# A change to a kernel

A Trainium2 kernel in raw Bass. Each change is traced through the code before it is run; then its result is given, and at the end why.

## The inputs

From the reference program:

~~~python
D_MODEL = 1024
BATCH = 1
SEQ = 512
DEPTH = 2
DEC_BATCH = 1
DEC_SEQ = 32
PAST_LEN = 256
CHUNK = 64
N_A_LAYERS = DEPTH // 2
N_B_LAYERS = DEPTH - N_A_LAYERS
CONV_CH = D_MODEL
CONV_WIDTH = 31
N_HEADS = 16
QK_NOPE = 64
QK_ROPE = 32
V_HEAD = 64
KV_LORA = 256
Q_LORA = 512
ROPE_THETA = 10000.0
QBLOCK = 128
NORM_EPS = 1e-6
ATTN_SCALE = 1.0 / math.sqrt(QK_NOPE + QK_ROPE)
kernel_name = 'yoco_conformer_conv_mla_stream_step'
_drawn_inputs = setup_inputs
def setup_inputs(seed: int = 0) -> dict:
    key = jax.random.key(seed)
    ks = jax.random.split(key, 24)
    f32 = jnp.float32
    nrm = lambda k, shape, fan: jax.random.normal(k, shape, f32) * (fan ** -0.5)
    gain = lambda k, shape: 1.0 + 0.05 * jax.random.normal(k, shape, f32)
    small = lambda k, shape: 0.02 * jax.random.normal(k, shape, f32)
    return {
        'x_prompt': jax.random.normal(ks[0], (BATCH, SEQ, D_MODEL), f32),
        'x_sample': jax.random.normal(ks[1], (DEC_BATCH, DEC_SEQ, D_MODEL), f32),
        'state_conv': jax.random.normal(ks[2], (N_A_LAYERS, DEC_BATCH, CONV_WIDTH - 1, CONV_CH), f32),
        'cache_kv_latent': jax.random.normal(ks[3], (DEC_BATCH, PAST_LEN, KV_LORA), f32),
        'cache_k_rope': jax.random.normal(ks[4], (DEC_BATCH, PAST_LEN, QK_ROPE), f32),
        'g_pre': gain(ks[5], (DEPTH, D_MODEL)),
        'g_post': gain(ks[6], (DEPTH, D_MODEL)),
        'w_a_in': nrm(ks[7], (N_A_LAYERS, D_MODEL, 3 * CONV_CH), D_MODEL),
        'w_a_dw': nrm(ks[8], (N_A_LAYERS, CONV_WIDTH, CONV_CH), CONV_WIDTH),
        'b_a_dw': small(ks[9], (N_A_LAYERS, CONV_CH)),
        'g_a_ln': gain(ks[10], (N_A_LAYERS, CONV_CH)),
        'b_a_ln': small(ks[11], (N_A_LAYERS, CONV_CH)),
        'w_a_out': nrm(ks[12], (N_A_LAYERS, CONV_CH, D_MODEL), CONV_CH),
        'g_kv_in': gain(ks[13], (D_MODEL,)),
        'w_kv_a': nrm(ks[14], (D_MODEL, KV_LORA + QK_ROPE), D_MODEL),
        'g_kv_a': gain(ks[15], (KV_LORA,)),
        'w_kv_b': nrm(ks[16], (KV_LORA, N_HEADS * (QK_NOPE + V_HEAD)), KV_LORA),
        'w_b_in': nrm(ks[17], (N_B_LAYERS, D_MODEL, Q_LORA + N_HEADS * V_HEAD), D_MODEL),
        'g_q_a': gain(ks[18], (N_B_LAYERS, Q_LORA)),
        'w_q_b': nrm(ks[19], (N_B_LAYERS, Q_LORA, N_HEADS * (QK_NOPE + QK_ROPE)), Q_LORA),
        'w_b_out': nrm(ks[20], (N_B_LAYERS, N_HEADS * V_HEAD, D_MODEL), N_HEADS * V_HEAD),
    }
def setup_inputs(seed=0):
    import zlib
    import numpy as np
    out = dict(_drawn_inputs(seed))
    spreads = {}
    factors = {}
    for name, (base, spread) in spreads.items():
        noise = np.random.default_rng([zlib.crc32(name.encode()), seed]).standard_normal(out[name].shape)
        drawn = base * np.exp(spread * noise) if base else spread * noise
        out[name] = __import__('jax').numpy.asarray(drawn.astype(out[name].dtype))
    for name, factor in factors.items():
        out[name] = (out[name] * factor).astype(out[name].dtype)
    return out
~~~

## The kernel

This version passes the check below. Parts that the changes do not touch are left out, as marked.

~~~python
from contextlib import ExitStack
import concourse.bass as bass
from concourse import mybir
F32 = mybir.dt.float32
F32R = mybir.dt.float32r
BF16 = mybir.dt.bfloat16
ALU = mybir.AluOpType
ACT = mybir.ActivationFunctionType
AX_X = mybir.AxisListType.X
P = 128
D = 1024
KD = D // P
SEQ, DEC, PAST = 512, 32, 256
T = SEQ + DEC
HB = T // 2
NB = 2
# ... lines 17 to 20 left out
HEADS, NOPE, ROPE, VH = 16, 64, 32, 64
# ... lines 22 to 25 left out
WIDTH = 31
HIST = WIDTH - 1
VCOLS = HIST + SEQ + HIST + DEC
CCOLS = VCOLS - HIST
CHUNK = 64
EPS = 1e-6
SCALE = 1.0 / float(NOPE + ROPE) ** 0.5
NEG = -1e30
MROWS = SEQ // P
# ... lines 35 to 40 stand in the diff
def tap_split(j):
# ... lines 42 to 48 stand in the diff
U_AO = U_IN + 8 * KD
# ... lines 50 to 52 left out
U_G = U_Z + 2 * KD
# ... lines 54 to 61 stand in the diff
AO_AFTER = (4, 6, 8, 9, 10)
# ... lines 63 to 66 left out
ZTASK = TASKS3.index(("z", 0, 0))
# ... lines 68 to 74 stand in the diff
    eng = {"rope": "dve", "nope": "act", "k": ("act", "dve")[half], "v": ("dve", "act")[m % 2]}[kind]
# ... lines 76 to 80 left out
QTASKS = max(i for i, t in enumerate(GTASKS) if t[0] in ("rope", "nope")) + 1
# ... lines 82 to 122 left out
V_DW = 32
V_BDW = V_DW + 8 * WIDTH
V_GLN, V_BLN, V_KVIN = V_BDW + 8, V_BDW + 16, V_BDW + 24
# ... lines 126 to 142 left out
def build(nc, x_t, state_t, ckv_t, ckr_t, w_in, w_ao, w_kv, w_bi, w_qb, w_kb, w_bo, vecs_d, cc_d, ss_d, krs_d,
          y_out, conv_out, c_out, kr_out):
    ctx = ExitStack()
    with ctx:
        def sem(name):
            return ctx.enter_context(nc.semaphore(name))
        def keep(name, shape, dt=F32, side="left"):
            return ctx.enter_context(nc.sbuf_tensor(name, shape, dt, side=side))
# ... lines 151 to 153 left out
        xT = keep("xT", [P, KD, T])
        zs = keep("zs", [P, KD, T])
        rlow_hi = keep("rlow_hi", [P, 8, 512], F32R)
        rlow_lo = keep("rlow_lo", [P, 8, 512], F32R)
        stage = keep("stage", [P, STAGES, 512])
        cc = keep("cc", [P, T])
        ss = keep("ss", [P, T])
        kr = keep("kr", [P, KEYS])
# ... lines 162 to 167 stand in the diff
        negmax = keep("negmax", [P, 2, 2])
        rowmax = keep("rowmax", [P, 2, 2])
        rowsum = keep("rowsum", [P, 2, 2])
        rinv = keep("rinv", [P, 2, 2])
        sq = keep("sq", [P, 4, HB], F32, "right")
# ... lines 173 to 175 left out
        right, (y, v, sig, prod, part, ysums, state) = region(
            "right", ("y", [P, KD, T], F32), ("v", [P, 2, VCOLS], F32), ("sig", [P, T], F32),
            ("prod", [P, PRODS, CCOLS], F32), ("part", [P, 2, CCOLS], F32),
            ("ysums", [P, 2, T], F32), ("state", [P, KD, HIST], F32))
# ... lines 180 to 196 left out
        right, (fsq,) = region("right", ("fsq", [P, NB, 6, HB], F32))
# ... lines 198 to 204 left out
        eye = mean_b[:, 0:P]
        ps = ctx.enter_context(nc.psum_tensor("ps", [P, 8, 512], F32))
# ... lines 207 to 210 left out
        cache_in, c_stored = sem("cache_in"), sem("c_stored")
        stage_in = [sem(f"stage_in{i}") for i in range(STAGES)]
        conv_out_done, rope_moved, krows_in, outs_done = (
            sem("conv_out_done"), sem("rope_moved"), sem("krows_in"), sem("outs_done"))
        hi_done = sem("hi_done")
        xsq_done, uhi_done = sem("xsq_done"), sem("uhi_done")
        sqrt_done = sem("sqrt_done")
        sig_done, z_evac, prod_done, ysq_done, gate_done = (
# ... lines 219 to 230 stand in the diff
        tap_done, y_ready = sem("tap_done"), sem("y_ready")
        ln_norm, yz_full = sem("ln_norm"), sem("yz_full")
        h_done, xn_full, xn_lo_dve = sem("h_done"), sem("xn_full"), sem("xn_lo_dve")
        xsum_done, xsum1_done = sem("xsum_done"), sem("xsum1_done")
        osum_done, hsum_done, qsum_done, fsum_done = sem("osum_done"), sem("hsum_done"), sem("qsum_done"), sem("fsum_done")
        kr_done, c_full, qn_full = sem("kr_done"), sem("c_full"), sem("qn_full")
        g_evac_dve, rope_done, max_done, prob_done, pt_evac_dve, att_done = (
            sem("g_evac_dve"), sem("rope_done"), sem("max_done"), sem("prob_done"), sem("pt_evac_dve"), sem("att_done"))
        oo_lo, y_done = sem("oo_lo"), sem("y_done")
        pool_self, y_done_pool = sem("pool_self"), sem("y_done_pool")
# ... lines 241 to 248 stand in the diff
            sem("scores_done"), sem("pt_done"), sem("pv_done"), sem("f_done"), sem("fstat_done"))
        def blk(b):
            return slice(b * HB, (b + 1) * HB)
# ... lines 252 to 256 left out
            return ps[:, 2 * q + b, 512 - HB:512] if b == 0 else ps[:, 2 * q + b, 0:HB]
# ... lines 258 to 263 stand in the diff
            n = unit_cols(u)
# ... lines 265 to 331 left out
        def _(sp):
# ... lines 333 to 376 left out
            for g in range(NG):
# ... lines 378 to 383 left out
                if g:
                    first = U_G + GU * (g + 1)
# ... lines 386 to 399 left out
        def _(act):
            def load_table(func):
                nc.scalar.activation(warm[:], ones[0:1, 0:1], func)
            act.wait_ge(const_set, 1)
            load_table(ACT.Sqrt)
            def xsquare(n):
# ... lines 406 to 422 stand in the diff
            hi(act, 3)
            for n in range(2 * KD):
                b, k = divmod(n, KD)
                act.wait_ge(u_full, n + 1)
                nc.scalar.activation(act_hi[:, k, blk(b)], ps[:, 6 + n % 2, 0:HB], ACT.Copy).then_inc(uhi_done, 1)
                if n < 4:
# ... lines 429 to 436 stand in the diff
                if j >= 2:
                    act.wait_ge(fold_done, folds(max(1, j - 2)))
                nc.scalar.activation(sq[:, 2 * (j % 2):2 * (j % 2) + 2, :], two(y[:, j, :]), ACT.Square).then_inc(ysq_done, 1)
            def tap_product(j, i):
# ... lines 441 to 446 left out
                nc.scalar.activation(prod[:, i % PRODS, :], v[:, j % 2, w:w + CCOLS], ACT.Copy,
                                     scale=vecs[:, V_DW + WIDTH * j + w:V_DW + WIDTH * j + w + 1]).then_inc(prod_done, 1)
# ... lines 449 to 507 left out
            load_table(ACT.Sqrt)
            for i in range(4, KD - 1):
                hi(act, U_AO + i)
            act.wait_ge(fold_done, folds(KD - 3))
# ... lines 512 to 524 stand in the diff
                nc.scalar.activation(y[:, m, blk(b)], ps[:, n % 4, 0:HB], ACT.Square).then_inc(osq_done, 1)
                nc.scalar.activation(zs[:, m, blk(b)], ps[:, n % 4, 0:HB], ACT.Copy).then_inc(o_evac, 1)
            def split_yz(n):
                b, k = divmod(n, KD)
# ... lines 529 to 536 stand in the diff
            load_table(ACT.Silu)
            hi(act, U_AO + KD + AO_EARLY - 1)
            for n in range(2 * KD):
                b, k = divmod(n, KD)
                act.wait_ge(ln_norm, n + 1)
                if n >= 2:
                    act.wait_ge(yz_full, n - 1)
                nc.scalar.activation(silu_out(n), y[:, k, blk(b)], ACT.Silu, bias=vecs[:, V_BLN + k:V_BLN + k + 1],
                                     scale=vecs[:, V_GLN + k:V_GLN + k + 1]).then_inc(ln_silu, 1)
# ... lines 546 to 563 left out
            def evac_p(p):
                kind, m, b = TASKS3[p]
                src = ps[:, p % 4, 0:HB]
# ... lines 567 to 572 left out
                elif m < KL:
                    nc.scalar.activation(y[:, m, blk(b)], src, ACT.Square).then_inc(psq_done, 1)
                    nc.scalar.activation(cf[:, m, blk(b)], src, ACT.Copy).then_inc(p_evac, 1)
                else:
                    if b:
                        act.wait_ge(kr_done, 1)
                    nc.scalar.activation(kr_ps[:], ps[0:2 * ROPE, p % 4, 0:HB], ACT.Copy).then_inc(p_evac, 1)
# ... lines 580 to 593 stand in the diff
            evac_o(13)
# ... lines 595 to 597 left out
            evac_o(14)
# ... lines 599 to 605 stand in the diff
            evac_p(1)
# ... lines 607 to 611 left out
            for i in range(KD + 4, 2 * KD - 1):
# ... lines 613 to 619 stand in the diff
            evac_p(5)
# ... lines 621 to 623 left out
            for k in range(KL):
                nc.scalar.activation(c_hi[:, k, T:KEYS], cf[:, k, T:KEYS], ACT.Copy).then_inc(c_hi_done, 1)
# ... lines 626 to 706 left out
            def evac_f(n):
# ... lines 708 to 711 left out
                nc.scalar.activation(fsq[:, b, m if m < 6 else m - 4, :], ps[:, f_bank(n), 0:HB], ACT.Square).then_inc(fsq_done, 1)
                if n < F_EVACS:
                    nc.scalar.activation(zs[:, m, blk(b)], ps[:, f_bank(n), 0:HB], ACT.Copy,
                                         scale=vecs[:, V_POST1 + m:V_POST1 + m + 1]).then_inc(f_evac, 1)
            act.wait_ge(att_done, NITEM)
            for n in range(len(O_LATE)):
# ... lines 718 to 728 stand in the diff
            def link(ins):
                self_count[0] += 1
                ins.then_inc(dve_self, 1)
# ... lines 732 to 761 stand in the diff
                nc.vector.tensor_tensor(act_lo[:, k, blk(b)], ps[:, 6 + n % 2, 0:HB], act_hi[:, k, blk(b)].bitcast(F32),
                                        ALU.subtract).then_inc(u_lo, 1)
# ... lines 764 to 774 stand in the diff
                                               scalar=vecs[:, V_PRE0 + k:V_PRE0 + k + 1],
                                               in1=stat(N_IN + b), op0=ALU.mult, op1=ALU.mult).then_inc(u_full, 1)
# ... lines 777 to 794 left out
            for j in range(KD):
# ... lines 796 to 801 left out
                for w in range(taps):
# ... lines 803 to 807 left out
                    if w == 0:
                        ins = nc.vector.tensor_scalar(dst, src, tap, vecs[:, V_BDW + j:V_BDW + j + 1], ALU.mult, ALU.add)
                    elif w == 1:
                        ins = nc.vector.tensor_scalar(dst, src, tap, None, ALU.mult)
                    else:
                        dve.wait_ge(tap_done, taps_issued - 1)
                        ins = nc.vector.scalar_tensor_tensor(out=dst, in0=src, scalar=tap, in1=dst,
# ... lines 815 to 826 left out
                ins = finish(outs, acc[0], rest)
                if last:
                    ins.then_inc(tap_done, 1)
# ... lines 830 to 832 left out
                    nc.vector.tensor_tensor(y[:, j, 0:SEQ], outs[0], ps[:, 0, 0:SEQ], ALU.add)
# ... lines 834 to 850 stand in the diff
                dve.wait_ge(gate_done, k + 1)
# ... lines 852 to 869 stand in the diff
                def scale(m):
                    dve.wait_ge(evacuated, count)
                    if m >= 3:
                        dve.wait_ge(done, KD * b + m - 2)
                    return link(nc.vector.scalar_tensor_tensor(
                        out=ps[:, RES_BANKS[b][m % 3], 0:HB], in0=zs[:, m, blk(b)], scalar=vecs[:, gain + m:gain + m + 1],
                        in1=stat(N_O[b]), op0=ALU.mult, op1=ALU.mult))
# ... lines 877 to 884 left out
            def rotate_keys(b):
# ... lines 886 to 888 left out
                dst = kr[2 * ROPE:3 * ROPE, blk(b)]
# ... lines 890 to 907 left out
            for i in range(1, 4):
# ... lines 909 to 916 stand in the diff
# ... lines 917 to 922 left out
# ... lines 923 to 933 stand in the diff
# ... lines 934 to 959 left out
# ... lines 960 to 966 stand in the diff
            variance(N_Q, pair(6), QL)
            for k in range(KL):
# ... lines 969 to 975 stand in the diff
                nc.vector.scalar_tensor_tensor(out=qa[:, k, :], in0=qa[:, k, :], scalar=vecs[:, V_QA + k:V_QA + k + 1],
                                               in1=rstd_b[:], op0=ALU.mult, op1=ALU.mult).then_inc(qn_full, 1)
            def gevac(n):
# ... lines 979 to 982 left out
                bank = task_bank(n)
                dve.wait_ge(g_done, n + 1)
                if kind == "rope":
                    src = ps[:, bank, 0:HB]
# ... lines 987 to 992 left out
                    at = link(nc.vector.tensor_tensor(rope_a[64:128, 1, :], src[0:64], ss[0:64, blk(half)], ALU.mult))
# ... lines 994 to 1068 left out
            for n, (b, k) in enumerate(O_LATE):
# ... lines 1070 to 1072 left out
            for b, more, count in ((0, 2, 4), (1, 2, 8), (0, 4, 10), (0, 2, 12)):
# ... lines 1074 to 1086 stand in the diff
                        return out, link(nc.vector.scalar_tensor_tensor(
                            out=out, in0=out, scalar=vecs[:, V_POST1 + m:V_POST1 + m + 1], in1=rstd,
                            op0=ALU.mult, op1=ALU.mult))
# ... lines 1090 to 1092 left out
                    return out, link(nc.vector.tensor_tensor(out, zs[:, m, blk(b)], rstd, ALU.mult))
                following = scale(0)
                for i, m in enumerate(tiles):
                    part_of, at = following
# ... lines 1097 to 1101 left out
        def _(pool):
# ... lines 1103 to 1231 left out
            nc.gpsimd.memset(ident[:], 0.0).then_inc(pool_set, 1)
            pool.wait_ge(pool_set, 3)
            nc.gpsimd.affine_select(out=ident[:], in_=ident[:], compare_op=ALU.not_equal, fill=1.0, base=0,
                                    pattern=[[-1, P]], channel_multiplier=1).then_inc(pool_set, 1)
            for u in range(U_G + KD, UNITS):
                for k in O_EARLY_AT.get({U_BO + 4: 30, U_BO + 5: 31}.get(u), ()):
# ... lines 1238 to 1244 stand in the diff
                for i, m in enumerate(tiles):
                    nc.gpsimd.tensor_tensor(zs[:, m, blk(b)], zs[:, m, blk(b)], rstd_b[:, blk(b)],
                                            ALU.mult).then_inc(pool_self, 1)
                    if i:
                        before = tiles[i - 1]
                        pool.wait_ge(pool_self, base + i)
                        nc.gpsimd.tensor_tensor(xT[:, before, blk(b)], xT[:, before, blk(b)], zs[:, before, blk(b)],
                                                ALU.add).then_inc(y_done_pool, 1)
                pool.wait_ge(pool_self, base + len(tiles))
                nc.gpsimd.tensor_tensor(xT[:, tiles[-1], blk(b)], xT[:, tiles[-1], blk(b)], zs[:, tiles[-1], blk(b)],
# ... lines 1255 to 1269 stand in the diff
                pe.wait_ge(diag_done, PE_TAPS)
                for i in range(PE_TAPS):
                    w = LAST_DVE_TAPS + i
                    first, last = i == 0, i == PE_TAPS - 1
                    nc.tensor.matmul(ps[:, 0, 0:SEQ], diags[i], v[:, (KD - 1) % 2, w:w + SEQ], start=first, stop=last)
                    ins = nc.tensor.matmul(ps[:, 1, 0:DEC], diags[i], v[:, (KD - 1) % 2, w + SEQ + HIST:w + CCOLS],
                                           start=first, stop=last)
                ins.then_inc(ptap_done, 1)
            for j in range(KD):
                if j == 0:
                    for b in range(NB):
                        for k in range(KD):
                            if b == 0:
# ... lines 1283 to 1288 stand in the diff
                                           act_lo[:, k, blk(b)], k == 0, k == KD - 1)
                                if b and k == KD - 1:
                                    last.then_inc(mt_done, 1)
                for i in range(2 if j == 0 else 0, 3):
# ... lines 1293 to 1301 left out
                    for k in range(KD):
# ... lines 1303 to 1305 left out
                        for b in range(NB):
# ... lines 1307 to 1325 stand in the diff
                        ready(pe, units + k)
                    if fresh is not None:
# ... lines 1328 to 1335 stand in the diff
                    last = nc.tensor.matmul(ps[:, bank, 0:HB], ones[:], src[:, i, :], start=i == 0, stop=i == tiles - 1)
# ... lines 1337 to 1348 stand in the diff
                    if k == KD - 1:
                        last.then_inc(o_done, 1)
            for n in range(O_FIRST, 2 * KD):
                b, m = divmod(n, KD)
                if n >= 4:
                    pe.wait_ge(o_evac, n - 3)
# ... lines 1355 to 1361 stand in the diff
                    last = square_sums(4 + b, y[:, 0:KL, blk(b)], KL)
                last.then_inc(pstat_done, 1)
            def qstat():
                pe.wait_ge(qsum_done, 2)
                for b in range(NB):
                    last = square_sums(6 + b, y[:, KL:KL + 2, blk(b)])
                last.then_inc(pstat_done, 1)
            for p, (kind, m, b) in enumerate(TASKS3):
# ... lines 1370 to 1374 left out
                if kind == "kv" and m == KL:
# ... lines 1376 to 1378 left out
                    last.then_inc(p_done, 1)
# ... lines 1380 to 1386 stand in the diff
                if n:
                    pe.wait_ge(g_evac_act, evacs("act", n - 1))
                    pe.wait_ge(g_evac_dve, evacs("dve", n - 1))
            def gtask(n):
                g, i = divmod(n, NTASK)
                kind, m, half, _ = GTASKS[i]
                bank = task_bank(n)
# ... lines 1394 to 1494 left out
                last.then_inc(pv_done, 1)
# ... lines 1496 to 1501 stand in the diff
                               o_lo[:, k, blk(b)], k == 0, k == KD - 1)
# ... lines 1503 to 1511 left out
            for i in range(STEPS):
# ... lines 1513 to 1523 left out
                for n in tasks[1:]:
# ... lines 1525 to 1540 stand in the diff
                for n in range(2, 4):
# ... lines 1542 to 1549 left out
            for n in range(4, 2 * KD):
# ... lines 1551 to 1556 left out
                fproduct(n, range(KD)).then_inc(f_done, 1)
# ... lines 1558 to 1563 stand in the diff
    import numpy as np
# ... lines 1565 to 1570 left out
    def columns(a):
# ... lines 1572 to 1619 left out
~~~

## The check

Each version is built for the chip and then run in the instruction-level simulator with its race detector on. The run must end, and the outputs must be finite and agree with the reference within bounds. A version can fail by a data race, a semaphore race, a deadlock, NaN or inf, wrong values, a read of memory that it has not written, or a refusal by the build. The simulator fills memory that was never written with NaN and refuses most reads of bytes that still belong to an earlier tile.

## Change 1, to the kernel above

~~~diff
--- before.py
+++ after.py
@@ -35,6 +35,9 @@
 QK = NOPE + ROPE + MROWS
 STAGES = 5
 RING = 16
+TOKENS = ((0, 91), (91, 91), (182, 90))
+ROWS = TOKENS[0][1]
+SELS = 2 * len(TOKENS)
 POOL_TAPS = 7
 PADDS = POOL_TAPS - 1
 LAST_DVE_TAPS, PE_TAPS = 10, 13
@@ -42,7 +45,8 @@
     return (LAST_DVE_TAPS, LAST_DVE_TAPS + PE_TAPS) if j == KD - 1 else (WIDTH - POOL_TAPS, WIDTH - POOL_TAPS)
 PRODS = 4
 GLU_AHEAD = (0, 3, 6, 6, 6, 6, 15)
-YMEAN, YSQ = (7, 4), (0, 1)
+YSUMS = (7, 5)
+YMEAN = (4, 7)
 def folds(j):
     return 2 * j
 U_IN = 0
@@ -54,8 +58,8 @@
 GU = KQ + KL
 U_BO = U_G + NG * GU
 UNITS = U_BO + 2 * KD
-FINAL_DVE, FINAL_POOL = ((0, 1, 2, 3), (4, 5, 6, 7, 3)), ((4, 5, 6, 7), (0, 1, 2))
-Y_ORDER = ((0, 4, 1, 5, 2, 3, 6, 7), (4, 0, 5, 6, 1, 7, 3, 2))
+FINAL_DVE, FINAL_POOL = ((0, 1, 2, 3), (3, 4, 5, 6, 7)), ((4, 5, 6, 7), (0, 1, 2))
+Y_ORDER = ((0, 4, 1, 5, 2, 3, 6, 7), (3, 0, 4, 5, 1, 6, 7, 2))
 F_EVACS = 12
 FSTAT_SLOTS = {13: (0, 1, 4), 14: (5,), 15: (2,)}
 AO_EARLY = 3
@@ -68,7 +72,7 @@
 C_AT, Q_AT = 4, 6
 RES_BANKS = ((6, 7, 5), (6, 7, 4))
 LN_RSTD = 5
-SILU_BANKS = ((6, 3), (6, 7))
+SILU_BANKS = ((6, 3), (6, 4))
 O_FIRST = 3
 N_IN, N_LN, N_O, N_H, N_KV, N_Q, N_F = 0, 2, (4, 6), (5, 7), 8, 9, 10
 def group_task(kind, m, half=0):
@@ -162,6 +166,11 @@
         vecs = keep("vecs", [P, NVEC])
         ones = keep("ones", [P, P])
         warm = keep("warm", [1, 1])
+        sel = keep("sel", [P, 2 * SELS - 1])
+        tmean = keep("tmean", [P, NB, len(TOKENS)])
+        tsquare = keep("tsquare", [P, NB, len(TOKENS)])
+        tvar = keep("tvar", [P, N_F + NB, len(TOKENS)])
+        trstd = keep("trstd", [P, N_F + NB, len(TOKENS)])
         mean_b = keep("mean_b", [P, T])
         rstd_b = keep("rstd_b", [P, T])
         var_b = keep("var_b", [P, T])
@@ -219,12 +228,13 @@
             sem("sig_done"), sem("z_evac"), sem("prod_done"), sem("ysq_done"), sem("gate_done"))
         state_put, fold_done = sem("state_put"), sem("fold_done")
         diag_done = sem("diag_done")
-        ln_silu, yz_hi, msq_done = sem("ln_silu"), sem("yz_hi"), sem("msq_done")
+        ln_silu, yz_hi = sem("ln_silu"), sem("yz_hi")
         o_evac, osq_done, hsq_done, xn_hi = sem("o_evac"), sem("osq_done"), sem("hsq_done"), sem("xn_hi")
         p_evac, psq_done, c_hi_done, qn_hi_done = sem("p_evac"), sem("psq_done"), sem("c_hi_done"), sem("qn_hi_done")
         g_evac_act, exp_done, pt_evac_act = sem("g_evac_act"), sem("exp_done"), sem("pt_evac_act")
         oe_hi, oe_lo = sem("oe_hi"), sem("oe_lo")
         oo_hi, f_evac, fsq_done = sem("oo_hi"), sem("f_evac"), sem("fsq_done")
+        rstd_copied = sem("rstd_copied")
         const_set, dve_self, var_done, rstd_done = sem("const_set"), sem("dve_self"), sem("var_done"), sem("rstd_done")
         scaled = sem("scaled")
         u_full, u_lo = sem("u_full"), sem("u_lo")
@@ -241,8 +251,10 @@
         mask_set = sem("mask_set")
         pool_set, lo_done, v_done, padd_done = sem("pool_set"), sem("lo_done"), sem("v_done"), sem("padd_done")
         yz_lo, xn_lo, c_lo_done, qn_lo_done = sem("yz_lo"), sem("xn_lo"), sem("c_lo_done"), sem("qn_lo_done")
-        xstat_done, mt_done, ystat_done, ymean_done, o_done, ostat_done, hstat_done = (
-            sem("xstat_done"), sem("mt_done"), sem("ystat_done"), sem("ymean_done"), sem("o_done"), sem("ostat_done"), sem("hstat_done"))
+        xstat_done, mt_done, ystat_done, o_done, ostat_done, hstat_done = (
+            sem("xstat_done"), sem("mt_done"), sem("ystat_done"), sem("o_done"), sem("ostat_done"), sem("hstat_done"))
+        tmean_done, xrstd_put, ymean_put, yrstd_put, orstd_put, hrstd_put, frstd_put = (
+            sem("tmean_done"), sem("xrstd_put"), sem("ymean_put"), sem("yrstd_put"), sem("orstd_put"), sem("hrstd_put"), sem("frstd_put"))
         ptap_done = sem("ptap_done")
         p_done, pstat_done, g_done = sem("p_done"), sem("pstat_done"), sem("g_done")
         scores_done, pt_done, pv_done, f_done, fstat_done = (
@@ -258,6 +270,10 @@
         def silu_out(n):
             b, k = divmod(n, KD)
             return ps[:, SILU_BANKS[b][k % 2], 0:HB]
+        def one_at(c, n):
+            return sel[:, SELS - 1 - c:SELS - 1 - c + n]
+        def ymean(b):
+            return ps[:, YMEAN[b], 0:HB]
         def two(ap):
             return ap.rearrange("p (b t) -> p b t", b=NB)
         def slot(u):
@@ -406,17 +422,19 @@
                 b, i = divmod(n, KD // 2)
                 act.wait_ge(x_in[n // 2], 16)
                 nc.scalar.activation(y[:, 2 * i:2 * i + 2, blk(b)], xT[:, 2 * i:2 * i + 2, blk(b)], ACT.Square).then_inc(xsq_done, 1)
-            def sqrt_of(n, b=None):
-                s = slice(0, T) if b is None else blk(b)
+            def sqrt_of(n):
                 act.wait_ge(var_done, n + 1)
-                nc.scalar.activation(var_b[:, s], var_b[:, s], ACT.Sqrt).then_inc(sqrt_done, 1)
+                nc.scalar.activation(var_b[:], var_b[:], ACT.Sqrt).then_inc(sqrt_done, 1)
+            def token_sqrt(n):
+                act.wait_ge(var_done, n + 1)
+                nc.scalar.activation(tvar[0:ROWS, n, :], tvar[0:ROWS, n, :], ACT.Sqrt).then_inc(sqrt_done, 1)
             for n in range(4):
                 xsquare(n)
             hi(act, 0)
             hi(act, 1)
             xsquare(4)
             xsquare(5)
-            sqrt_of(N_IN, 0)
+            token_sqrt(N_IN)
             xsquare(6)
             xsquare(7)
             hi(act, 2)
@@ -429,8 +447,8 @@
                     hi(act, 4 + n)
                 if n >= KD:
                     hi(act, n)
-                if n == 6:
-                    sqrt_of(N_IN + 1, 1)
+                if n == 5:
+                    token_sqrt(N_IN + 1)
                     load_table(ACT.Sigmoid)
             def ysquare(j):
                 act.wait_ge(y_ready, j + 1)
@@ -512,13 +530,8 @@
             act.wait_ge(y_ready, KD)
             for b in range(NB):
                 nc.scalar.activation(sq[:, 2 + b, :], y[:, KD - 1, blk(b)], ACT.Square).then_inc(ysq_done, 1)
-            def mean_square(b):
-                act.wait_ge(ymean_done, b + 1)
-                nc.scalar.activation(rstd_b[:, blk(b)], ps[:, YMEAN[b], 0:HB], ACT.Square, scale=1.0 / D).then_inc(msq_done, 1)
-            mean_square(0)
             hi(act, U_AO + KD - 1)
             evac_z(KD - 1)
-            mean_square(1)
             def evac_o(n):
                 b, m = divmod(n, KD)
                 act.wait_ge(o_done, n + 1)
@@ -529,8 +542,7 @@
                 act.wait_ge(yz_full, n + 1)
                 nc.scalar.activation(act_hi[:, k, blk(b)], y[:, k, blk(b)], ACT.Copy).then_inc(yz_hi, 1)
             for b in range(NB):
-                act.wait_ge(var_done, N_LN + b + 1)
-                nc.scalar.activation(var_b[:, blk(b)], ps[:, YSQ[b], 0:HB], ACT.Sqrt).then_inc(sqrt_done, 1)
+                token_sqrt(N_LN + b)
                 if b == 0:
                     for i in range(AO_EARLY - 1):
                         hi(act, U_AO + KD + i)
@@ -580,14 +592,14 @@
             load_table(ACT.Sqrt)
             for n in range(4, 8):
                 evac_o(n)
-            sqrt_of(N_O[0], 0)
+            token_sqrt(N_O[0])
             for n, tiles in ((8, ()), (9, (0, 1, 2)), (10, (3, 4, 5, 6)), (11, (7,))):
                 evac_o(n)
                 for i in tiles:
                     hsquare(i)
             for u in range(U_KV, U_KV + 5):
                 hi(act, u)
-            sqrt_of(N_H[0], 0)
+            token_sqrt(N_H[0])
             evac_o(12)
             for u in range(U_KV + 5, U_KV + 7):
                 hi(act, u)
@@ -599,7 +611,7 @@
             evac_o(15)
             for u in range(U_Q, U_Q + 4):
                 hi(act, u)
-            sqrt_of(N_O[1], 1)
+            token_sqrt(N_O[1])
             evac_p(0)
             for u in range(U_Q + 4, U_Q + 6):
                 hi(act, u)
@@ -613,7 +625,7 @@
                 hsquare(i)
             evac_p(3)
             hsquare(2 * KD - 1)
-            sqrt_of(N_H[1], 1)
+            token_sqrt(N_H[1])
             evac_p(4)
             for i in range(KD, KD + 4):
                 xn_split(i)
@@ -718,11 +730,17 @@
                 oo_split(n)
             for i in range(KD):
                 hi(act, U_BO + KD + i)
+            def rstd_copy(b):
+                act.wait_ge(frstd_put, b + 1)
+                nc.scalar.activation(rstd_b[:, blk(b)], ps[:, 4 + b, 0:HB], ACT.Copy).then_inc(rstd_copied, 1)
             for n in range(2 * KD):
                 evac_f(n)
                 if n == 12:
-                    sqrt_of(N_F, 0)
-            sqrt_of(N_F + 1, 1)
+                    token_sqrt(N_F)
+                if n == 13:
+                    rstd_copy(0)
+            token_sqrt(N_F + 1)
+            rstd_copy(1)
         @block.vector
         def _(dve):
             self_count = [0]
@@ -732,30 +750,36 @@
                 return self_count[0]
             nc.vector.memset(v[:, :, 0:HIST], 0.0)
             nc.vector.memset(ones[:], 1.0).then_inc(const_set, 1)
+            nc.vector.memset(sel[:], 0.0).then_inc(const_set, 1)
+            dve.wait_ge(const_set, 2)
+            nc.vector.memset(sel[:, SELS - 1:SELS], 1.0).then_inc(const_set, 1)
             def fold(sums, more, got, count, done, after=0):
                 dve.wait_ge(got, count)
                 if after:
                     dve.wait_ge(done, after)
                 nc.vector.tensor_tensor(sums, sums, more, ALU.add).then_inc(done, 1)
-            def variance(n, src, count, b=None):
-                s = slice(0, T) if b is None else blk(b)
-                dst = var_b[:, s] if b is not None else two(var_b[:])
-                nc.vector.tensor_scalar(dst, src, 1.0 / count, EPS, ALU.mult, ALU.add).then_inc(var_done, 1)
+            def variance(n, src, count):
+                nc.vector.tensor_scalar(two(var_b[:]), src, 1.0 / count, EPS, ALU.mult, ALU.add).then_inc(var_done, 1)
+            def token_variance(n, bank):
+                nc.vector.tensor_scalar(tvar[0:ROWS, n, :], ps[0:ROWS, bank, 0:len(TOKENS)], 1.0 / D, EPS,
+                                        ALU.mult, ALU.add).then_inc(var_done, 1)
             def stat(n):
                 bank = {N_IN: 4, N_IN + 1: 5, N_LN: LN_RSTD, N_LN + 1: LN_RSTD, N_O[0]: 4, N_O[1]: 5,
                         N_H[0]: 4, N_H[1]: 5}[n]
                 return ps[:, bank, 0:HB]
-            def inverse(n, dst=None, b=None):
-                s = slice(0, T) if b is None else blk(b)
+            def inverse(n):
                 dve.wait_ge(sqrt_done, n + 1)
-                nc.vector.reciprocal(dst[:, s] if dst is not None else stat(n), var_b[:, s]).then_inc(rstd_done, 1)
+                nc.vector.reciprocal(rstd_b[:], var_b[:]).then_inc(rstd_done, 1)
                 dve.wait_ge(rstd_done, n + 1)
+            def token_inverse(n):
+                dve.wait_ge(sqrt_done, n + 1)
+                nc.vector.reciprocal(trstd[0:ROWS, n, :], tvar[0:ROWS, n, :]).then_inc(rstd_done, 1)
             for i in range(1, 4):
                 fold(y[:, 0:2, blk(0)], y[:, 2 * i:2 * i + 2, blk(0)], xsq_done, i + 1, xsum_done, i - 1 if i > 1 else 0)
             fold(y[:, 0, blk(0)], y[:, 1, blk(0)], xsq_done, 4, xsum_done, 3)
             dve.wait_ge(xstat_done, 1)
-            variance(N_IN, ps[:, 4, 0:HB], D, 0)
-            inverse(N_IN, None, 0)
+            token_variance(N_IN, 4)
+            token_inverse(N_IN)
             def u_split(n):
                 b, k = divmod(n, KD)
                 dve.wait_ge(uhi_done, n + 1)
@@ -764,11 +788,13 @@
             dve.wait_ge(vecs_in, 16)
             for n in range(2 * KD):
                 b, k = divmod(n, KD)
-                if n == 5:
+                if n == 4:
                     dve.wait_ge(xstat_done, 2)
-                    variance(N_IN + 1, ps[:, 5, 0:HB], D, 1)
-                if n == KD:
-                    inverse(N_IN + 1, None, 1)
+                    token_variance(N_IN + 1, 5)
+                if n == 6:
+                    token_inverse(N_IN + 1)
+                if k == 0:
+                    dve.wait_ge(xrstd_put, b + 1)
                 if n >= 2:
                     dve.wait_ge(u_lo, n - 1)
                 nc.vector.scalar_tensor_tensor(out=ps[:, 6 + n % 2, 0:HB], in0=xT[:, k, blk(b)],
@@ -834,17 +860,22 @@
                     ins = nc.vector.tensor_tensor(y[:, j, SEQ:T], outs[1], ps[:, 1, 0:DEC], ALU.add)
                 ins.then_inc(y_ready, 1)
             def moments(b):
-                sums = ps[:, YSQ[b], 0:HB]
-                dve.wait_ge(msq_done, b + 1)
+                w = len(TOKENS)
+                sums, squares = ps[0:ROWS, YSUMS[b], 0:w], ps[0:ROWS, YSUMS[b], w:2 * w]
+                mean, square, var = tmean[0:ROWS, b, :], tsquare[0:ROWS, b, :], tvar[0:ROWS, N_LN + b, :]
                 dve.wait_ge(ystat_done, b + 1)
-                n = link(nc.vector.scalar_tensor_tensor(out=sums, in0=sums, scalar=1.0 / D, in1=rstd_b[:, blk(b)],
+                nc.vector.tensor_scalar(mean, sums, -1.0 / D, None, ALU.mult).then_inc(tmean_done, 1)
+                dve.wait_ge(tmean_done, b + 1)
+                n = link(nc.vector.tensor_tensor(square, mean, mean, ALU.mult))
+                dve.wait_ge(dve_self, n)
+                n = link(nc.vector.scalar_tensor_tensor(out=var, in0=squares, scalar=1.0 / D, in1=square,
                                                         op0=ALU.mult, op1=ALU.subtract))
                 dve.wait_ge(dve_self, n)
-                nc.vector.tensor_scalar(sums, sums, 0.0, EPS, ALU.max, ALU.add).then_inc(var_done, 1)
+                nc.vector.tensor_scalar(var, var, 0.0, EPS, ALU.max, ALU.add).then_inc(var_done, 1)
             def centre(n):
                 b, k = divmod(n, KD)
-                return link(nc.vector.scalar_tensor_tensor(out=y[:, k, blk(b)], in0=ps[:, YMEAN[b], 0:HB], scalar=-1.0 / D,
-                                                           in1=y[:, k, blk(b)], op0=ALU.mult, op1=ALU.add))
+                dve.wait_ge(ymean_put, b + 1)
+                return link(nc.vector.tensor_tensor(y[:, k, blk(b)], ymean(b), y[:, k, blk(b)], ALU.add))
             def gate(n):
                 b, k = divmod(n, KD)
                 dve.wait_ge(ln_silu, n + 1)
@@ -852,18 +883,21 @@
                 nc.vector.tensor_tensor(y[:, k, blk(b)], silu_out(n), zs[:, k, blk(b)], ALU.mult).then_inc(yz_full, 1)
             moments(0)
             moments(1)
-            inverse(N_LN, None, 0)
+            token_inverse(N_LN)
             centred = centre(0)
             for n in range(2 * KD):
                 b, k = divmod(n, KD)
                 following = centre(n + 1) if n + 1 < 2 * KD else 0
+                if n == 0:
+                    token_inverse(N_LN + 1)
                 if n == KD:
-                    dve.wait_ge(ln_norm, KD)
-                    inverse(N_LN + 1, None, 1)
+                    gate(n - 1)
+                if k == 0:
+                    dve.wait_ge(yrstd_put, b + 1)
                 dve.wait_ge(dve_self, centred)
                 nc.vector.tensor_tensor(y[:, k, blk(b)], y[:, k, blk(b)], stat(N_LN + b), ALU.mult).then_inc(ln_norm, 1)
                 centred = following
-                if n >= 1:
+                if n >= 1 and n != KD:
                     gate(n - 1)
             gate(2 * KD - 1)
             def residual(b, gain, evacuated, count, done, between=None):
@@ -909,8 +943,9 @@
                 ofold(0, i)
             for b in range(NB):
                 dve.wait_ge(ostat_done, b + 1)
-                variance(N_O[b], ps[:, 4 + b, 0:HB], D, b)
-                inverse(N_O[b], None, b)
+                token_variance(N_O[b], 4 + b)
+                token_inverse(N_O[b])
+                dve.wait_ge(orstd_put, b + 1)
                 def between(m, b=b):
                     if m == 5:
                         hfold(b, 1)
@@ -923,11 +958,13 @@
                 if b == 0:
                     ofold(1, 1)
                 dve.wait_ge(hstat_done, b + 1)
-                variance(N_H[b], ps[:, 6 + b, 0:HB], D, b)
+                token_variance(N_H[b], 6 + b)
                 if b == 0:
                     scale_unit(dve, U_KV + 5)
+                token_inverse(N_H[b])
+                if b == 0:
                     scale_unit(dve, U_KV + 6)
-                inverse(N_H[b], None, b)
+                dve.wait_ge(hrstd_put, b + 1)
                 dve.wait_ge(h_done, KD * (b + 1))
                 for m in range(KD):
                     nc.vector.tensor_tensor(zs[:, m, blk(b)], stat(N_H[b]), xT[:, m, blk(b)], ALU.mult).then_inc(xn_full, 1)
@@ -960,7 +997,7 @@
             dve.wait_ge(kr_done, 2)
             dve.wait_ge(pstat_done, 1)
             variance(N_KV, pair(4), LORA)
-            inverse(N_KV, rstd_b)
+            inverse(N_KV)
             for u in range(U_Z + KD + 4, U_Z + KD + 5):
                 scale_unit(dve, u)
             dve.wait_ge(pstat_done, 2)
@@ -969,7 +1006,7 @@
                 nc.vector.scalar_tensor_tensor(out=cf[:, k, 0:T], in0=cf[:, k, 0:T], scalar=vecs[:, V_KVA + k:V_KVA + k + 1],
                                                in1=rstd_b[:], op0=ALU.mult, op1=ALU.mult).then_inc(c_full, 1)
             dve.wait_ge(c_full, KL)
-            inverse(N_Q, rstd_b)
+            inverse(N_Q)
             for u in range(U_Z + KD + 5, U_G):
                 scale_unit(dve, u)
             for k in range(KQ):
@@ -1074,13 +1111,17 @@
                 fold(fsq[:, b, 0:2, :], fsq[:, b, more:more + 2, :], fsq_done, count, fsum_done, {10: 1, 12: 3}.get(count, 0))
             for b in range(NB):
                 dve.wait_ge(fstat_done, b + 1)
-                variance(N_F + b, ps[:, 4 + b, 0:HB], D, b)
-                inverse(N_F + b, rstd_b, b)
+                token_variance(N_F + b, 4 + b)
+                token_inverse(N_F + b)
+                if b:
+                    dve.wait_ge(frstd_put, NB + 1)
                 dve.wait_ge(f_evac, F_EVACS)
                 tiles = FINAL_DVE[b]
                 def scale(i, b=b, tiles=tiles):
                     m = tiles[i]
-                    rstd = rstd_b[:, blk(b)]
+                    rstd = ps[:, 4, 0:HB] if b and m < 4 else rstd_b[:, blk(b)]
+                    if m >= 4 or not b:
+                        dve.wait_ge(rstd_copied, b + 1)
                     if b and m >= 4:
                         dve.wait_ge(fsq_done, 2 * KD)
                         out = ps[:, m - 4, 0:HB]
@@ -1238,7 +1279,7 @@
                     rest(zs[:, k, blk(0)], o_hi[:, k, blk(0)], o_lo[:, k, blk(0)], k + 1, oe_lo, oe_hi)
                 lo(pool, u)
             for b in range(NB):
-                pool.wait_ge(rstd_done, N_F + b + 1)
+                pool.wait_ge(rstd_copied, b + 1)
                 pool.wait_ge(f_evac, F_EVACS)
                 tiles = FINAL_POOL[b]
                 base = len(FINAL_POOL[0]) * b
@@ -1255,15 +1296,26 @@
                                         ALU.add).then_inc(y_done_pool, 1)
         @block.tensor
         def _(pe):
-            def sums(bank, src, k, done=None):
-                ins = nc.tensor.matmul(ps[:, bank, 0:HB], ones[:], src, start=k == 0, stop=k == KD - 1)
-                if done is not None:
-                    ins.then_inc(done, 1)
-            pe.wait_ge(const_set, 1)
+            def token_sums(bank, c, width, src, first, last):
+                for i, (at, n) in enumerate(TOKENS):
+                    ins = nc.tensor.matmul(ps[0:n, bank, c:c + width], src[:, at:at + n], one_at(i, width),
+                                           start=first and i == 0, stop=last and i == len(TOKENS) - 1)
+                return ins
+            def spread(dst, columns):
+                for i, (at, n) in enumerate(TOKENS):
+                    ins = nc.tensor.matmul(dst[:, at:at + n], columns[0:n, i:i + 1].to_broadcast([n, P]), eye[0:n, 0:n],
+                                           start=True, stop=True)
+                return ins
+            def rstd_spread(n, bank, done):
+                pe.wait_ge(rstd_done, n + 1)
+                spread(ps[:, bank, 0:HB], trstd[:, n, :]).then_inc(done, 1)
+            pe.wait_ge(const_set, 3)
             def xstat(b):
                 pe.wait_ge(xsum1_done if b else xsum_done, 4)
-                nc.tensor.matmul(ps[:, 4 + b, 0:HB], ones[:], y[:, 0, blk(b)], start=True, stop=True).then_inc(xstat_done, 1)
+                token_sums(4 + b, 0, len(TOKENS), y[:, 0, blk(b)], True, True).then_inc(xstat_done, 1)
             xstat(0)
+            pe.wait_ge(pool_set, 2)
+            rstd_spread(N_IN, 4, xrstd_put)
             def last_taps():
                 pe.wait_ge(v_done, KD)
                 pe.wait_ge(state_put, KD)
@@ -1283,6 +1335,8 @@
                                 ready(pe, k)
                                 if k == 2:
                                     xstat(1)
+                                if k == KD - 1:
+                                    rstd_spread(N_IN + 1, 5, xrstd_put)
                             pe.wait_ge(u_lo, KD * b + k + 1)
                             for t in range(2):
                                 last = mm3(half_of(t, b), cols(slot(k), P * t), act_hi[:, k, blk(b)],
@@ -1307,19 +1361,29 @@
                             last = mm3(half_of(t % 2, b), w, act_hi[:, k, blk(b)], act_lo[:, k, blk(b)],
                                        k == 0, k == KD - 1)
                     last.then_inc(mt_done, 1)
-            def ysum(out, src, first):
-                return nc.tensor.matmul(out, ones[:], src, start=first, stop=not first)
+            w = len(TOKENS)
+            def ysum(src, b, squares, first, last):
+                for i, (at, n) in enumerate(TOKENS):
+                    ins = nc.tensor.matmul(ps[0:n, YSUMS[b], 0:2 * w], src[:, at:at + n], one_at(w * squares + i, 2 * w),
+                                           start=first and i == 0, stop=last and i == w - 1)
+                return ins
+            def ysums_of(b):
+                ysum(ysums[:, 0, blk(b)], b, 0, True, False)
+                ysum(ysums[:, 1, blk(b)], b, 1, False, False)
             pe.wait_ge(fold_done, folds(KD - 2))
-            ysum(ps[:, YMEAN[0], 0:HB], ysums[:, 0, blk(0)], True)
+            ysums_of(0)
             pe.wait_ge(y_ready, KD)
+            ysum(y[:, KD - 1, blk(0)], 0, 0, False, False)
+            ysums_of(1)
             for b in range(NB):
-                mean, squares = ps[:, YMEAN[b], 0:HB], ps[:, YSQ[b], 0:HB]
                 if b:
-                    ysum(mean, ysums[:, 0, blk(b)], True)
-                ysum(mean, y[:, KD - 1, blk(b)], False).then_inc(ymean_done, 1)
-                ysum(squares, ysums[:, 1, blk(b)], True)
+                    ysum(y[:, KD - 1, blk(1)], 1, 0, False, False)
                 pe.wait_ge(ysq_done, KD + b)
-                ysum(squares, sq[:, 2 + b, :], False).then_inc(ystat_done, 1)
+                ysum(sq[:, 2 + b, :], b, 1, False, True).then_inc(ystat_done, 1)
+            for b in range(NB):
+                pe.wait_ge(tmean_done, b + 1)
+                spread(ymean(b), tmean[:, b, :]).then_inc(ymean_put, 1)
+            rstd_spread(N_LN, LN_RSTD, yrstd_put)
             def product(bank, units, m, b, kts, stats=None, fresh=None):
                 for k in kts:
                     if m == 0 and b == 0:
@@ -1328,8 +1392,8 @@
                         fresh(k)
                     last = mm3(ps[:, bank, 0:HB], cols(slot(units + k), P * m), act_hi[:, k, blk(b)],
                                act_lo[:, k, blk(b)], k == 0, k == KD - 1)
-                    if stats is not None and k == KD // 2 - 1:
-                        stats()
+                    if stats is not None and k in stats:
+                        stats[k]()
                 return last
             def square_sums(bank, src, tiles=2):
                 for i in range(tiles):
@@ -1337,12 +1401,22 @@
                 return last
             def ostat(b):
                 pe.wait_ge(osum_done, 3 * (b + 1))
-                square_sums(4 + b, y[:, 0:2, blk(b)]).then_inc(ostat_done, 1)
+                token_sums(4 + b, 0, len(TOKENS), y[:, 0, blk(b)], True, False)
+                token_sums(4 + b, 0, len(TOKENS), y[:, 1, blk(b)], False, True).then_inc(ostat_done, 1)
             def hstat(b):
                 pe.wait_ge(hsum_done, 3 * (b + 1))
-                square_sums(6 + b, y[:, 0:2, blk(b)]).then_inc(hstat_done, 1)
+                token_sums(6 + b, 0, len(TOKENS), y[:, 0, blk(b)], True, False)
+                token_sums(6 + b, 0, len(TOKENS), y[:, 1, blk(b)], False, True).then_inc(hstat_done, 1)
+            def ospread(b):
+                rstd_spread(N_O[b], 4 + b, orstd_put)
+            def hspread(b):
+                rstd_spread(N_H[b], 4 + b, hrstd_put)
+            MID, END = KD // 2 - 1, KD - 1
             pe.wait_ge(z_evac, KD)
             for k in range(KD):
+                if k == KD - 2:
+                    pe.wait_ge(ln_norm, KD)
+                    rstd_spread(N_LN + 1, LN_RSTD, yrstd_put)
                 pe.wait_ge(yz_lo, k + 1)
                 for m in range(O_FIRST):
                     last = product(m, U_AO, m, 0, [k])
@@ -1355,7 +1429,8 @@
                 if n == KD:
                     pe.wait_ge(yz_lo, 2 * KD)
                 product(n % 4, U_AO + 8 * (m // 4), m % 4, b, range(KD),
-                        {KD: lambda: ostat(0), KD + 4: lambda: hstat(0)}.get(n)).then_inc(o_done, 1)
+                        {KD: {MID: lambda: ostat(0), END: lambda: ospread(0)},
+                         KD + 4: {MID: lambda: hstat(0), END: lambda: hspread(0)}}.get(n)).then_inc(o_done, 1)
             def cstat():
                 pe.wait_ge(psq_done, 2 * KL + KQ)
                 for b in range(NB):
@@ -1380,7 +1455,8 @@
                     continue
                 def xn_ready(k, b=b):
                     pe.wait_ge(xn_lo_dve if k % 2 else xn_lo, KD // 2 * b + k // 2 + 1)
-                stats = {0: lambda: ostat(1), 4: lambda: hstat(1), 10: lambda: cstat(), ZTASK: lambda: qstat()}.get(p)
+                stats = {0: {MID: lambda: ostat(1), END: lambda: ospread(1)}, 4: {MID: lambda: hstat(1), END: lambda: hspread(1)},
+                         10: {MID: cstat}, ZTASK: {MID: qstat}}.get(p)
                 product(p % 4, units, col, b, range(KD), stats,
                         xn_ready if (kind, m) == ("kv", 0) else None).then_inc(p_done, 1)
             def wait_evacs(n):
@@ -1496,6 +1572,8 @@
             def fproduct(n, kts):
                 m, b = FTASKS[n]
                 for k in kts:
+                    if n == 13 and k == KD // 2:
+                        rstd_spread(N_F, 4, frstd_put)
                     if n in FSTAT_SLOTS and k == KD // 2:
                         fstat1(FSTAT_SLOTS[n])
                     last = mm3(ps[:, f_bank(n), 0:HB], cols(slot(U_BO + 8 * (m // 4) + k), P * (m % 4)), o_hi[:, k, blk(b)],
@@ -1525,16 +1603,15 @@
                     gtask(n)
             def fstat0():
                 pe.wait_ge(fsum_done, 4)
-                for i in range(2):
-                    last = nc.tensor.matmul(ps[:, 4, 0:HB], ones[:], fsq[:, 0, i, :], start=i == 0, stop=i == 1)
-                last.then_inc(fstat_done, 1)
+                token_sums(4, 0, len(TOKENS), fsq[:, 0, 0, :], True, False)
+                token_sums(4, 0, len(TOKENS), fsq[:, 0, 1, :], False, True).then_inc(fstat_done, 1)
             def fstat1(slots, last=False):
                 for i in slots:
                     if i < 2:
                         pe.wait_ge(fsum_done, 2)
                     else:
                         pe.wait_ge(fsq_done, {4: 13, 5: 14, 2: 15, 3: 16}[i])
-                    ins = nc.tensor.matmul(ps[:, 5, 0:HB], ones[:], fsq[:, 1, i, :], start=i == 0, stop=last)
+                    ins = token_sums(5, 0, len(TOKENS), fsq[:, 1, i, :], i == 0, last)
                 return ins
             pe.wait_ge(att_done, NITEM - 1)
             for k in range(O_EARLY):
@@ -1558,6 +1635,9 @@
                 if n == 12:
                     fstat0()
             fstat1((3,), True).then_inc(fstat_done, 1)
+            rstd_spread(N_F + 1, 5, frstd_put)
+            pe.wait_ge(rstd_copied, 1)
+            rstd_spread(N_F + 1, 4, frstd_put)
 def kernel(x_prompt, x_sample, state_conv, cache_kv_latent, cache_k_rope,
            g_pre, g_post, w_a_in, w_a_dw, b_a_dw, g_a_ln, b_a_ln, w_a_out,
            g_kv_in, w_kv_a, g_kv_a, w_kv_b, w_b_in, g_q_a, w_q_b, w_b_out):
~~~

### Trace

1. The hunks in order.
- Constants: TOKENS (91, 91, 90), ROWS=91, SELS=6, YSUMS=(7,5), YMEAN=(4,7), SILU_BANKS[1]=(6,4), and reordered FINAL_DVE, FINAL_POOL and Y_ORDER.
- New SBUF: `sel` [128,11], `tmean`, `tsquare`, `tvar`, `trstd`.
- Semaphores: `msq_done` and `ymean_done` go; `rstd_copied`, `tmean_done` and the six `*_put` names arrive.
- Helpers `one_at`, `ymean`.
- ACT: `token_sqrt`, no `mean_square`, new `rstd_copy`.
- DVE: `sel` memsets, `token_variance`, `token_inverse`, new `moments`, `centre`, loop order, put waits, final stage.
- Pool waits `rstd_copied` instead of `rstd_done`.
- PE: `token_sums`, `spread`, `rstd_spread`, `ysum`, and MID/END hooks.

2. `sel` has width 11 with its one at column 5. `one_at(c, n)` is `sel[:, 5-c:5-c+n]`: c=0, n=6 gives 5:11, c=5 gives 0:6, and the one lands at column c. DVE raises const_set to 1 (ones), 2 (zeros), waits for 2, then writes the one as 3. PE waits for 3, so `sel` is written before use.

3. `token_sums`: lhsT is [128, n], rhs [128, 3], output [n, 3]. Does row 90 of column 2 stay unwritten, since the third matmul has 90 rows? The first matmul writes rows 0 to 90 of all three columns with start, column 2 receiving zeros. Later ones add. All of ps[0:91, bank, 0:3] is finite; the unused entry becomes EPS and `spread` reads only `columns[0:90, 2:3]`.

4. `spread`: stationary [n, 128] broadcast, moving `eye[0:n, 0:n]`, output [128, n], giving column value j at token j on every partition. Widths 91+91+90=272=HB, within one bank. The outputs are disjoint columns, each a one-matmul group: a later start clears the bits but, by the Trainium skill's PSUM page, not the data. `eye` is `mean_b[:, 0:P]`; its writer is left out. The printed `pool.wait_ge(pool_set, 3)` follows the ident memset, so two increments precede it, consistent with the added `pe.wait_ge(pool_set, 2)`. No printed line overwrites `mean_b` afterwards.

5. Input norm, deadlock question. PE at b=0, k=2 runs xstat(1) with u_lo at 2. DVE at n=4 waits xstat_done 2, then raises var_done to 2. ACT at n=5 needs u_full 6, supplied by DVE's n=5, and then does the sqrt. DVE at n=6 needs sqrt_done 2 and raises rstd_done to 2. PE at k=7 has needed u_lo 7; DVE at n=8 itself waits u_lo 7 after the put wait, so that split is issued before n=8. No cycle. Banks 4 and 5 hold the spreads and `stat` reads 4 and 5.

6. LayerNorm sums. `ysum` writes six columns: sums at 0..2, squares at 3..5. Bank 7 is started by ysums_of(0), bank 5 by ysums_of(1), so neither start clears the other group. Order for b=0: ysums, y[7], then `sq[2]` after ysq_done 8 and ystat_done 1. For b=1: ysq_done 9 and ystat_done 2.

7. Does spread(ymean(1)) into bank 7 overwrite squares that `moments(0)` still reads? PE waits tmean_done 2. DVE raises that in `moments(1)`, after the wait on dve_self for the instruction that reads bank 7's squares. Closed. rstd_spread(N_LN, 5) waits rstd_done 3, after `moments(1)` finished with bank 5. The sign is right: tmean=-sum/D, its square is unchanged, and `centre` adds it.

8. Removing `mean_square` drops ACT's ymean_done waits. Does `centre` overwrite y too soon? ymean_put comes after PE's ystat loop for both halves, which waited on ysq_done 9, so ACT's squares and PE's reads are over.

9. Loop: at n=8 DVE runs gate(7), then waits yrstd_put 2. PE issues that spread at k=6 after ln_norm 8 and yz_lo 6. ln_norm 8 comes from n=7; gate(5) was issued at n=6. The ACT order of `split_yz` is left out; it must issue split 5 before silu(8), which waits ln_norm 9. Silu(7) already requires yz_full 6, and nothing printed places the split later. Bank 5 is overwritten only after all eight b=0 normalisations. Bank 4 as silu_out(9) follows ln_norm 10, past centre(7).

10. Residual norms. ospread(0) sits at n=8, k=7; ACT's token_sqrt(N_O[0]) needs only evac_o(4..7), before evac_o(8). hspread(0) sits at n=12 END; ACT's sqrt precedes evac_o(12). ospread(1) at p=0 END comes after xn_ready 7; ACT's sqrt stands immediately before evac_p(0), so the splits PE needs for p=0 already preceded it. The DVE `xn_lo_dve` splits are left out, and the order relative to orstd_put 2 cannot be checked. hspread(1) at p=4 END has its sqrt before evac_p(4). The counters run N_O0=4, N_H0=5, N_O1=6, N_H1=7 in both program orders. hspread(0) rewrites bank 4 only after hstat_done and rstd_done 6, past every residual read of it.

11. Final norm. PE n=13, k=4 waits rstd_done 11; ACT's token_sqrt(N_F) follows evac_f(12), before evac_f(13), so no cycle. rstd_copy(0) waits frstd_put 1 and reads bank 4; PE refills bank 4 only after rstd_copied 1. rstd_copy(1) waits frstd_put 2 and reads bank 5, while bank 4 is being written. DVE b=1 waits frstd_put 3; m=3 reads bank 4, m=4..7 wait rstd_copied 2 and use SBUF. Tiles 3..7 with Pool's 0..2 cover all eight, and Y_ORDER lists each tile once.

12. Operand rules: u scaling, xn, `centre`, `moments` and the m=3 product each take one PSUM input; the in-place ones for m≥4 take rstd from SBUF. Pool touches only SBUF. New SBUF is 380 bytes per partition; growth is small and no total can be formed.

13. Weighing: no certain fault stands. The riskiest new access is the reuse of bank 7 for ymean(1), closed by `pe.wait_ge(tmean_done, b + 1)` behind DVE's dve_self wait. What remains is the left-out lifetime of `eye` and the left-out split order around the new PE waits, either of which could hang or corrupt. The forecast is a pass.

Verdict before the run: it passes the check (chance of passing: 77 in 100).

### Result

The version passed the check. It also gave the right result on a Trainium2 chip.

## Why change 1 passed

A near version failed with a data race:

~~~text
PsumBankConflict: PSUM bank conflict (core 0): Activation READ(ps) and the earlier DVE READ(ps) both use PSUM bank 4, partitions 0-31, and nothing orders them: the earlier instruction is DVE instruction #829 and engine Activation is only synchronized with DVE instructions through #823.
Prior Instruction I-3645 : DVE TensorTensor wait:S[y_done]>=2 out=[dt.float32@ps_set+3584:[[4096, 128], [1, 272]]] in=[dt.float32@zs_set+1632:[[4352, 128], [1, 272]], dt.float32@ps_set+2048:[[4096, 128], [1, 272]]] op=AluOpType.mult  update:S[dve_self]++1
[cut]
~~~

From that version to this one:

~~~diff
--- before.py
+++ after.py
@@ -1114,14 +1114,15 @@
                 token_variance(N_F + b, 4 + b)
                 token_inverse(N_F + b)
-                dve.wait_ge(frstd_put, b + 1)
+                if b:
+                    dve.wait_ge(frstd_put, NB + 1)
                 dve.wait_ge(f_evac, F_EVACS)
                 tiles = FINAL_DVE[b]
                 def scale(i, b=b, tiles=tiles):
                     m = tiles[i]
-                    rstd = ps[:, 4 + b, 0:HB]
+                    rstd = ps[:, 4, 0:HB] if b and m < 4 else rstd_b[:, blk(b)]
+                    if m >= 4 or not b:
+                        dve.wait_ge(rstd_copied, b + 1)
                     if b and m >= 4:
-                        rstd = rstd_b[:, blk(b)]
                         dve.wait_ge(fsq_done, 2 * KD)
-                        dve.wait_ge(rstd_copied, b + 1)
                         out = ps[:, m - 4, 0:HB]
                         return out, link(nc.vector.scalar_tensor_tensor(
@@ -1636,4 +1637,6 @@
             fstat1((3,), True).then_inc(fstat_done, 1)
             rstd_spread(N_F + 1, 5, frstd_put)
+            pe.wait_ge(rstd_copied, 1)
+            rstd_spread(N_F + 1, 4, frstd_put)
 def kernel(x_prompt, x_sample, state_conv, cache_kv_latent, cache_k_rope,
            g_pre, g_post, w_a_in, w_a_dw, b_a_dw, g_a_ln, b_a_ln, w_a_out,
~~~

The near version broke in the final norm. In bank 4, PE's first `rstd_spread(N_F, 4, frstd_put)` is read by ACT in `rstd_copy(0)`. DVE needs the same values for its b=0 tiles.

The near version let DVE read `ps[:, 4 + b, 0:HB]` after `frstd_put` 1, the same event that releases ACT's copy, so nothing ordered the two reads. The message fits: DVE's `TensorTensor` reads `ps_set+2048`, which is 4·512, bank 4, and `zs_set+1632`, which is 3·544, tile 3 of b=0. It does not name ACT's instruction; it is likely `rstd_copy(0)`.

Here `if m >= 4 or not b:` makes every b=0 tile wait `rstd_copied`, and the line that sets `rstd` has it read `rstd_b` in SBUF. For b=1, only m=3 takes its `rstd` from PSUM, in bank 4. It waits `frstd_put` 3, which PE raises after `pe.wait_ge(rstd_copied, 1)`. So `rstd_copy(0)` has finished before the refill, and `rstd_copy(1)` reads bank 5.

The rule comes from the message, and the Trainium skill's PSUM page agrees: two engines in one bank and quadrant collide even when both only read. The version ran correctly on a chip; no chip run of the near version is given.

The trace in hindsight. The forecast was right. One detail is false: step 1 lists `FINAL_POOL` among the reordered constants, but the diff leaves its value `((4, 5, 6, 7), (0, 1, 2))` unchanged. Nothing later in the trace rests on it. Step 11 comes closest to the deciding place: it follows `rstd_copied` 1, `frstd_put` 3, bank 4 for m=3 and SBUF for m=4..7. It never sets DVE's b=0 reads against ACT's read of bank 4, so the pair that failed in the near version is not closed there. Step 13 names bank 7 as riskiest instead. Steps 9 and 10 rested on left-out split order, and step 4 on the left-out writer of `eye`. The pass settles those doubts for this run.

To carry over. When a broadcast statistic is put in a PSUM bank for several consumers, check every pair of engines that read that bank, not only the writer against each reader. A shared semaphore that releases both readers gives them no order.
